# A change to a kernel

A Trainium2 kernel in raw Bass. Each change is traced through the code before it is run; then its result is given, and at the end why.

## The inputs

From the reference program:

~~~python
D_MODEL = 1024
BATCH = 1
SEQ = 1024
DEPTH = 2
GRID_W = 64
CTX_LEN = 256
W_CONV = D_MODEL
W_LRU = D_MODEL
W_EVEN = W_CONV + W_LRU
N_LRU_HEADS = 8
LRU_HEAD_DIM = W_LRU // N_LRU_HEADS
CONV_WIDTH = 31
CONV_PAD = (15, 15)
SHORT_CONV_WIDTH = 4
SHORT_CONV_PAD = (2, 1)
LRU_C = 8.0
W_POOL = 2 * D_MODEL
POOL_WINDOWS = (2, 4, 8, 16)
N_POOL_GROUPS = len(POOL_WINDOWS)
POOL_GROUP_DIM = W_POOL // N_POOL_GROUPS
N_EVEN = (DEPTH + 1) // 2
N_ODD = DEPTH // 2
RMS_EPS = 1e-6
LN_EPS = 1e-5
PLE_DIM = 256
N_MIXERS = 2
EPS = 1e-6
GLA_HEADS = 4
GLA_KEY_DIM = D_MODEL // 2
GLA_VAL_DIM = D_MODEL
GLA_DK = GLA_KEY_DIM // GLA_HEADS
GLA_DV = GLA_VAL_DIM // GLA_HEADS
GLA_GATE_RANK = 16
GLA_GATE_NORMALIZER = 16.0
GLA_CHUNK = 64
GLA_IN = 2 * GLA_KEY_DIM + 2 * GLA_VAL_DIM + GLA_GATE_RANK
FOX_HEADS = 16
FOX_WIDTH = D_MODEL
FOX_HD = FOX_WIDTH // FOX_HEADS
FOX_BLOCK = 128
FOX_IN = 4 * FOX_WIDTH + FOX_HEADS
N_GLA = (DEPTH + 1) // 2
N_FOX = DEPTH // 2
def setup_inputs(seed=0):
    out = dict(first_inputs(seed))
    for name, value in second_inputs(seed + 1).items():
        if name != "x":
            out[name + "_2"] = value
    return out
def setup_inputs(seed=0):
    import zlib
    import numpy as np
    out = dict(_drawn_inputs(seed))
    spreads = {}
    factors = {'ev_conv_b': 8.0,
     'ev_ln_g': 5.155,
     'ev_ln_b': 8.0,
     'ev_b_r': 8.0,
     'ev_b_i': 8.0,
     'od_scale': 2.907,
     'norm_mixer_2': 2.912,
     'gla_o_norm_2': 5.949,
     'fox_q_norm_2': 8.0,
     'fox_k_norm_2': 8.0,
     'ple_norm_2': 8.0,
     'final_norm_2': 2.715}
    for name, (base, spread) in spreads.items():
        noise = np.random.default_rng([zlib.crc32(name.encode()), seed]).standard_normal(out[name].shape)
        drawn = base * np.exp(spread * noise) if base else spread * noise
        out[name] = __import__('jax').numpy.asarray(drawn.astype(out[name].dtype))
    for name, factor in factors.items():
        out[name] = (out[name] * factor).astype(out[name].dtype)
    return out
~~~

## The kernel

This version passes the check below. Parts that the changes do not touch are left out, as marked.

~~~python
import numpy as np
import concourse.bass as bass
from concourse import mybir
F32, F32R, BF16 = mybir.dt.float32, mybir.dt.float32r, mybir.dt.bfloat16
ALU, ACT, AX = mybir.AluOpType, mybir.ActivationFunctionType, mybir.AxisListType
P = 128
D = 1024
T = 1024
C = 256
KT = D // P
TC = T + C
HALF = 512
TAPS, PAD = 31, 15
ROW = 64
CH = 64
DK, DV = 128, 256
FH = 64
LRU_C = 8.0
KB = 1024
# ... lines 20 to 64 left out
def build(nc, dram, out):
    base = (nc.sbuf_base + 31) // 32 * 32
    R0, R1, MISC = base + 32 * KB - 160, base + 96 * KB - 160, base + 160 * KB - 160
    assert MISC + 48 * KB <= nc.sbuf_usable_end, (MISC, nc.sbuf_usable_end)
    def sb(name, cols, at, dt=F32):
        return nc.alloc_sbuf_tensor_at("t_" + name, [P, cols], dt, offset=at)
    sems = {}
    def S(name):
        if name not in sems:
            sems[name] = nc.alloc_semaphore(name)
        return sems[name]
    wst = [sb(f"wst{i}", 1024, base + i * 4 * KB) for i in range(2)]
    wh = [sb(f"wh{i}", 1024, base + (2 + i) * 4 * KB, F32R) for i in range(2)]
    wl = [sb(f"wl{i}", 1024, base + (4 + i) * 4 * KB, F32R) for i in range(2)]
# ... lines 79 to 86 left out
    silc = sb("silc", 16, sm + 512)
# ... lines 88 to 102 left out
    h_hi, h_lo = sb("h_hi", 8192, R0, F32R), sb("h_lo", 8192, R0 + 32 * KB, F32R)
    y_hi, y_lo = sb("y_hi", 8192, R1, F32R), sb("y_lo", 8192, R1 + 32 * KB, F32R)
    xr = sb("xr", 8192, MISC)
    xs_ = sb("rs", 1024, MISC + 32 * KB)
# ... lines 107 to 109 left out
    ident, ones, heads = V("ident", 0, P), V("ones", 0, P), V("heads", 0, P)
    ps = nc.alloc_psum_tensor("ps", [P, 8, HALF], F32)
    def slot(s, cols=1024):
        return ps[:, 2 * s:2 * s + 2, :].rearrange("p a b -> p (a b)")[:, 0:cols]
# ... lines 114 to 116 left out
    def bank(b, lo=0, hi=HALF):
        return ps[:, b, lo:hi]
    def scratch(name, n, cols=1024):
        return nc.dram_tensor(name, [n * P, cols], F32, kind="Internal").ap()
# ... lines 121 to 135 left out
    def begin(eng, phase):
        k = PHASES.index(phase)
        if k:
            eng.wait_ge(S("phase_ended"), 3 * k)
    def end(eng):
        eng.sem_inc(S("phase_ended"), 1)
    hc_hi, hc_lo = sb("hc_hi", 2048, R1, F32R), sb("hc_lo", 2048, R1 + 8 * KB, F32R)
    L0 = R1 + 16 * KB
# ... lines 144 to 150 left out
    tt = [sb("tt0", TC, L0 + 7 * 5120), sb("tt1", TC, MISC + 32 * KB)]
    sg = sb("sg", T, L0 + 8 * 5120)
    acc1 = sb("acc1", T, L0 + 8 * 5120 + 4096)
    uc = sb("uc", 8192, MISC)
    XB0, XBC = 2, 2 + T + 1 + 2
    xbp = sb("xbp", XBC + C + 1, MISC + 32 * KB + 5120)
    upad = sb("upad", T + 2 * PAD, MISC + 32 * KB + 5120 + 5152)
    assert 4 * (XBC + C + 1) <= 5152 and 5120 + 5152 + 4 * (T + 2 * PAD) <= 16 * KB
    d_hi, d_lo = sb("d_hi", 4096, MISC, F32R), sb("d_lo", 4096, MISC + 16 * KB, F32R)
    gs = [sb(f"gs{i}", T, MISC + (32 + 4 * i) * KB) for i in range(2)]
    up = sb("up", 8 * 80, MISC + 40 * KB)
    pa, pb = sb("pa", 8 * 80, MISC + 40 * KB + 2560), sb("pb", 8 * 80, MISC + 40 * KB + 5120)
    qin, kin, kdec, cum, te = (sb(nm, T, MISC + 4 * i * KB) for i, nm in enumerate(["qin", "kin", "kdec", "cum", "te"]))
    vt = sb("vt", 2048, MISC + 20 * KB)
    kdt = sb("kdt", T, MISC + 28 * KB)
    att = sb("att", T, MISC + 32 * KB)
    st = sb("st", 2048, MISC + 36 * KB)
    cmask = sb("cmask", T, MISC + 44 * KB)
    alr = sb("alr", T, R1 + 60 * KB)
    osq = sb("osq", 2048, MISC)
    pair_buf = []
# ... lines 172 to 178 stand in the diff
    pth = [sb(f"pth{i}", HALF, R1 + (48 + 2 * i) * KB, F32R) for i in range(4)]
    ptl = [sb(f"ptl{i}", HALF, R1 + (56 + 2 * i) * KB, F32R) for i in range(4)]
    yf = sb("yf", 8192, R1)
    fz = [sb(f"fz{i}", T, MISC + 4 * i * KB) for i in range(4)]
    STEPS = [divmod(s, 8) for s in range(16)]
    UNITS = [(s, lo, min(lo + 4, t + 1)) for s, (_, t) in enumerate(STEPS) for lo in range(0, t + 1, 4)]
    UNITS_OF = [[q for q, un in enumerate(UNITS) if un[0] == s] for s in range(16)]
    NU = len(UNITS)
    def step_of(p, par, s):
        return (p, par, s) if s < 16 else (p + 1, 1 - par, s - 16)
    assert NU % 3 == 0 and NU % 4 == 0
    pf = sb("pf", 2048, R1 + 16 * KB)
    p_hi, p_lo = sb("p_hi", 2048, R1, F32R), sb("p_lo", 2048, R1 + 8 * KB, F32R)
    block_cm = nc.Block()
    block = block_cm.__enter__()
    modw = sb("modw", 16384, R1)
    ctxr = sb("ctxr", 2048, MISC + 32 * KB)
    squares = sb("squares", 10 * T, R0)
# ... lines 197 to 202 stand in the diff
        sp.dma_start(xr[:, :].rearrange("p (k t) -> p k t", k=KT),
                     dram["xT"].rearrange("(k p) t -> p k t", p=P)).then_inc(S("x_loaded"), 16)
        sp.dma_start(ctxr[:, :].rearrange("p (k t) -> p k t", k=KT),
                     dram["ctxT"].rearrange("(k p) t -> p k t", p=P)).then_inc(S("ctx_loaded"), 16)
        for c in range(NCHUNK):
            if c >= 4:
                sp.wait_ge(S("mod_used"), c - 3)
            sp.dma_start(modw[:, (c % 4) * 4096:(c % 4 + 1) * 4096],
                         dram["w_mod"][c * P:(c + 1) * P, :]).then_inc(S(f"mod_loaded{c % 4}"), 16)
        for s, (name, times, widths) in enumerate(STREAMS):
            total = sum(widths)
            with sp.Fori(0, times) as i:
                at = 0
                for j, w in enumerate(widths):
                    n = first[name] + j + i * len(widths)
                    sp.wait_ge(S("w_split"), n + 1)
                    sp.dma_start(wst[j % 2][:, 0:w],
                                 dram[name][bass.ds(i * P, P), at:at + w]).then_inc(S(f"w_loaded{j % 2}"), 16)
                    at += w
        sp.wait_ge(S("out_stored"), 16 * KT)
    @block.gpsimd
    def _(pool):
# ... lines 225 to 232 left out
        for name, times, widths in STREAMS:
            gla = name == "w_gla_in"
            with pool.Fori(0, times) as i:
                for j, w in enumerate(widths):
                    n = first[name] + j + i * len(widths)
                    if gla and j == 4:
# ... lines 239 to 247 left out
                    pool.wait_ge(S("w_used"), n + 1)
                    pool.sem_inc(S("pool_begun"), 1)
                    pool.tensor_copy(wh[j % 2][:, 0:w], wst[j % 2][:, 0:w]).then_inc(S("w_high"), 1)
# ... lines 251 to 254 left out
    def _(pe):
# ... lines 256 to 262 left out
        def wtile(s, kts=8, off=0):
            return [(wh[s][:, off + 128 * k:off + 128 * k + 128], wl[s][:, off + 128 * k:off + 128 * k + 128])
                    for k in range(kts)]
        def project(s, dst, hi, lo, kts=8, off=0, kt0=0, ready=None, chunks=None, start=True, stop=True,
                    ks=None):
            for k in ks or range(kts):
                w1, w2 = wtile(s, kts, off)[k]
                if ready:
                    ready(k)
                for c0, cn, o in chunks or [(0, HALF, dst[:, 0:HALF]), (HALF, HALF, dst[:, HALF:2 * HALF])]:
                    src = o[1:] if isinstance(o, tuple) else (hi, lo)
                    o = o[0] if isinstance(o, tuple) else o
                    stride = T if len(o.shape) and src[0] is not hc_hi else C
                    x1 = src[0][:, (kt0 + k) * stride + c0:(kt0 + k) * stride + c0 + cn]
                    x2 = src[1][:, (kt0 + k) * stride + c0:(kt0 + k) * stride + c0 + cn]
                    pe.matmul(o, w1, x1, start=start and k == 0, stop=False)
                    pe.matmul(o, w1, x2, start=False, stop=False)
                    last = pe.matmul(o, w2, x1, start=False, stop=stop and k == kts - 1)
            return last
        def take(name, i, j):
            per = len(next(w for nm, _, w in STREAMS if nm == name))
            pe.wait_ge(S("w_split"), first[name] + j + 3 + i * per)
        pe.wait_ge(S("vec_loaded"), 16)
        def stats(r, sums=xs_):
            pe.wait_ge(S("sq_ready"), r + 1)
            for b in range(2):
                last = pe.matmul(bank(6 + b), ones, sums[:, b * HALF:(b + 1) * HALF], start=True, stop=True)
            last.then_inc(S("stats"), 1)
        def hready(r):
            return lambda k: pe.wait_ge(S("h_ready"), 8 * r + k + 1)
        pe.sem_inc(S("w_used"), 2)
        stats(0, sq0)
# ... lines 295 to 311 stand in the diff
            j = 6 * q
            nm = "w_even_in"
            evac = lambda n: pe.wait_ge(S("e_evac"), 8 * h + n)
            used = lambda ins: ins.then_inc(S("w_used"), 1)
            full = lambda dst, c: [(0, HALF, dst[:, 0:HALF]), (HALF, HALF, dst[:, HALF:2 * HALF])] + \
                ([(0, C, (c, hc_hi, hc_lo))] if c is not None else [])
            evac(6)
            take(nm, i, j)
            used(project(j % 2, slot(0), h_hi, h_lo, chunks=full(slot(0), bank(6, 0, C)),
                         ready=lambda k: pe.wait_ge(S("h_ready"), k + 1)))
            evac(7)
            take(nm, i, j + 1)
            used(project((j + 1) % 2, slot(1), h_hi, h_lo))
            evac(8)
            take(nm, i, j + 2)
            used(project(j % 2, slot(2), h_hi, h_lo))
            take(nm, i, j + 3)
            pe.wait_ge(S("e_ul"), h + 1)
            for g, (sl, b, wait) in enumerate([(0, 7, lambda: evac(9)), (1, 6, lambda: pe.wait_ge(S("e_va"), h + 1)),
                                               (2, 7, lambda: evac(11)), (0, 6, lambda: evac(12))]):
                wait()
                w1 = wh[(j + 3) % 2][:, g * P:(g + 1) * P]
                w2 = wl[(j + 3) % 2][:, g * P:(g + 1) * P]
                for o, c0, cn in ((slot(sl)[:, 0:HALF], 0, HALF), (slot(sl)[:, HALF:T], HALF, HALF), (bank(b, 0, C), T, C)):
                    pe.matmul(o, w1, u_hi[:, c0:c0 + cn], start=True, stop=False)
                    pe.matmul(o, w1, u_lo[:, c0:c0 + cn], start=False, stop=False)
                    last = pe.matmul(o, w2, u_hi[:, c0:c0 + cn], start=False, stop=True)
# ... lines 339 to 341 left out
            take(nm, i, j + 4)
# ... lines 343 to 351 left out
        pe.wait_ge(S("w_used"), first["w_even_out"] + 2)
        end(pe)
        begin(pe, "even_out")
        for k in range(KT):
            for b in range(2):
                last = pe.matmul(bank(6 + b), ones, uc[:, k * T + b * HALF:k * T + (b + 1) * HALF],
                                 start=(k == 0), stop=(k == KT - 1))
        last.then_inc(S("ln_sum"), 1)
        def out_pair(nm, i, parts, ring, tiles):
            for q in range(2):
                pe.wait_ge(S(ring), 8 * out_pair.call[nm] + 2 * i + q + 1)
            j = 0
            for p_, (hi, lo, ready) in enumerate(parts):
                for q in range(2):
                    take(nm, i, j)
                    project(j % 2, slot(q), hi, lo, ready=ready if q == 0 else None, start=(p_ == 0),
                            stop=(p_ == len(parts) - 1)).then_inc(S("w_used"), 1)
                    j += 1
        out_pair.call = {"w_even_out": 0, "w_odd_out_a": 1, "w_odd_out_b": 2, "w_gla_out": 3, "w_fox_out": 4}
        for k in range(KT):
            pe.wait_ge(S("ln_sq"), k + 1)
            for b in range(2):
                last = pe.matmul(bank(6 + b), ones, tmp[k % 2][:, b * HALF:(b + 1) * HALF],
                                 start=(k == 0), stop=(k == KT - 1))
            last.then_inc(S("ln_var"), 1)
        with pe.Fori(0, 4) as i:
            out_pair("w_even_out", i, [(h_hi, h_lo, lambda k: pe.wait_ge(S("yb_loaded"), 32)),
                                       (y_hi, y_lo, lambda k: pe.wait_ge(S("ya_ready"), k + 1))], "x_added", 4)
        pe.wait_ge(S("w_used"), first["w_odd_in_a"] + 2)
        stats(1)
        end(pe)
        def odd_groups(part):
            nm = "w_odd_in_" + "ab"[part]
            def group(i):
# ... lines 386 to 396 stand in the diff
                    take(nm, i, 4 + 2 * j)
                    project(0, slot(a), h_hi, h_lo).then_inc(S("w_used"), 1)
                    act(10) if j == 0 else act(12) if j == 1 else yev(3 + j)
                    take(nm, i, 5 + 2 * j)
                    if j == 0:
                        pe.wait_ge(S("o_d"), 4 * g + 4)
                    project(1, slot(b), d_hi, d_lo, kts=4).then_inc(S("w_used"), 1)
            with pe.Fori(0, 2) as i:
                group(i)
            pe.wait_ge(S("w_used"), first["w_odd_out_" + "ab"[part]] + 2)
            end(pe)
        def out_phase(nm, ready, stat, after, operand=(y_hi, y_lo)):
            with pe.Fori(0, 4) as i:
                out_pair(nm, i, [(*operand, ready)], "x_added", 2)
            pe.wait_ge(S("w_used"), first[after] + 2)
# ... lines 412 to 418 stand in the diff
        begin(pe, "odd_b")
        odd_groups(1)
        begin(pe, "oout_b")
        out_phase("w_odd_out_b", None, 2, "w_gla_rank")
# ... lines 423 to 440 stand in the diff
            return last
        def gla_head(i):
            nm = "w_gla_in"
            pe.wait_ge(S("g_alr"), 1)
            pe.wait_ge(S("g_go"), i + 1)
            pe.wait_ge(S("a2_loaded"), 16 * i + 16)
            for b in range(2):
                last = pe.matmul(bank(6 + b), a2s[0:16, :],
                                 alr[0:16, b * HALF:(b + 1) * HALF], start=True, stop=True)
            last.then_inc(S("g_lg"), 1)
# ... lines 451 to 461 stand in the diff
                                 qin[:, b * P:(b + 1) * P], start=True, stop=True)
            last.then_inc(S("g_pe"), 1)
            for b in range(8):
                last = pe.transpose(slot(1)[:, b * P:(b + 1) * P], kdec[:, b * P:(b + 1) * P], ident)
            last.then_inc(S("g_pe"), 1)
            pe.wait_ge(S("g_kdt"), i + 1)
            for r in range(4):
                if r >= 2:
                    pe.wait_ge(S("g_st"), 16 * i + 4 * (r - 1) + 1)
                for c in range(4):
                    n = 4 * r + c
                    lo = 64 * (n % 2)
                    last = pe.matmul(kv_at(n), kdt[lo:lo + 64, (n // 2) * P:(n // 2 + 1) * P],
                                     vt[lo:lo + 64, (n // 2) * DV:(n // 2 + 1) * DV], start=True, stop=True)
# ... lines 476 to 479 left out
                if r in (1, 3):
                    for b in range(4 * (r // 2), 4 * (r // 2) + 4):
                        pe.wait_ge(S("g_st"), 16 * i + 2 * b + 2)
                        for v in range(2):
                            o = slot(v)[:, b * P:(b + 1) * P]
                            pe.matmul(o, vt[:, b * DV + v * P:b * DV + (v + 1) * P], att[:, b * P:(b + 1) * P],
                                      start=True, stop=False)
                            for c in range(2):
# ... lines 488 to 490 left out
                                last = pe.matmul(slot(v)[:, b * P + c * 64:b * P + c * 64 + 64],
                                                 st[:, (n % 8) * DV + v * P:(n % 8) * DV + (v + 1) * P],
# ... lines 493 to 495 left out
            take(nm, i, 4)
            project(0, slot(2), h_hi, h_lo).then_inc(S("w_used"), 1)
            pe.wait_ge(S("g_sq"), i + 1)
            for b in range(2):
                for v in range(2):
                    last = pe.matmul(bank(6 + b), ones, osq[:, v * T + b * HALF:v * T + (b + 1) * HALF],
                                     start=(v == 0), stop=(v == 1))
            last.then_inc(S("g_ss"), 1)
            take(nm, i, 5)
            pe.wait_ge(S("g_g0"), i + 1)
            project(1, slot(2), h_hi, h_lo).then_inc(S("w_used"), 1)
        with pe.Fori(0, 4) as i:
            gla_head(i)
        pe.wait_ge(S("w_used"), first["w_gla_out"] + 2)
        end(pe)
        begin(pe, "gout")
        out_phase("w_gla_out", None, 4, "w_ple_0")
        def ple(r):
            nm = f"w_ple_{r}"
            def two(i):
                for q in range(2):
# ... lines 517 to 519 left out
                    with_round(nm, m, 0)
                    project(0, slot(2 * q), p_hi, p_lo, kts=2).then_inc(S("w_used"), 1)
                    with_round(nm, m, 1)
                    project(1, slot(2 * q + 1), h_hi, h_lo, ready=hready(3 + 2 * r)).then_inc(S("w_used"), 1)
            def with_round(nm, m, j):
                pe.wait_ge(S("w_split"), first[nm] + j + 3 + m * 2)
            with pe.Fori(0, 4) as i:
                two(i)
# ... lines 528 to 536 stand in the diff
            project(j, slot(0), h_hi, h_lo, kts=4, kt0=4 * j, ready=lambda k, j=j: hready(4)(4 * j + k),
                    start=(j == 0), stop=(j == 1)).then_inc(S("w_used"), 1)
# ... lines 539 to 545 stand in the diff
                if n == min(at):
                    free()
                    take(nm, p, j)
                for k in at[n]:
                    last = project(j % 2, slot(3), h_hi, h_lo, ks=(k,))
                if n == max(at):
                    last.then_inc(S("w_used"), 1)
            if n in Q_AT:
                tile_part(0, Q_AT, lambda: None if first_pair else pe.wait_ge(S("f_g"), p))
            if n in K_AT:
                tile_part(1, K_AT, lambda: pe.wait_ge(S("f_nrm"), 2 * p + 1))
            if n in G_AT:
                tile_part(3, G_AT, lambda: pe.wait_ge(S("f_vl"), p + 1))
            if n in (7, 15):
                j = (n - 7) // 8
                pe.wait_ge(S("f_sq"), 2 * p + j + 1)
                b = pair_buf_of(project_pair.par)[("qh_f", "kh_f")[j]]
                for c in range(2):
# ... lines 564 to 576 stand in the diff
            B, (hh, t) = pair_buf[par], STEPS[s]
            rows = slice(64 * hh, 64 * hh + 64)
            if s == 0:
                pe.wait_ge(S("f_low"), 2 * p + 2)
            for q in UNITS_OF[s]:
                _, lo, hi = UNITS[q]
                pe.wait_ge(S("f_max"), NU * p + q + 1)
                o = bank(q % 3, 0, (hi - lo) * P)
                a, b = slice(t * P, (t + 1) * P), slice(lo * P, hi * P)
                pe.matmul(o, B["qh"][rows, a], B["kh"][rows, b], start=True, stop=False)
                pe.matmul(o, B["qh"][rows, a], B["kl"][rows, b], start=False, stop=False)
                last = pe.matmul(o, B["ql"][rows, a], B["kh"][rows, b], start=False, stop=hi <= t)
                if hi == t + 1:
                    last = pe.matmul(bank(q % 3, (hi - lo - 1) * P, (hi - lo) * P), idb[:, :], tri[:, :],
                                     start=False, stop=True)
                last.then_inc(S("f_qk"), 1)
        def turn(p, s):
            pe.wait_ge(S("f_prob"), 16 * p + s + 1)
            for q in UNITS_OF[s]:
                _, lo, hi = UNITS[q]
                pe.wait_ge(S("f_pt"), NU * p + q + 1)
                for b in range(lo, hi):
                    last = pe.transpose(bank(3 + q % 2, (b - lo) * P, (b - lo + 1) * P),
                                        lg[s % 2][:, b * P:(b + 1) * P], ident)
                last.then_inc(S("f_t"), 1)
        def values(p, par, s):
            B, (hh, t) = pair_buf[par], STEPS[s]
# ... lines 604 to 617 left out
        def attend(p, par, s, scored=True, project_next=True):
            c, cpar, cs = step_of(p, par, s)
            project_pair.par = 1 - cpar
            if project_next:
                project_pair(c + 1, cs, 0)
            turn(c, cs)
            if scored:
                scores(*step_of(p, par, s + 2))
            if project_next:
                project_pair(c + 1, cs, 1)
            if s:
                values(*step_of(p, par, s - 1))
        pe.sem_inc(S("f_t"), 3)
        pe.sem_inc(S("f_pv"), 4)
        project_pair.par = 0
        for it in range(16):
            for half in range(2):
                project_pair(0, it, half, first_pair=True)
# ... lines 636 to 639 left out
        def rest_and_first(p, par, last_next=True):
            for s in range(2, 18):
                attend(p, par, s, project_next=last_next or s < 16)
# ... lines 643 to 646 left out
        for s in range(2, 16):
            attend(7, 1, s, scored=s < 14, project_next=False)
        values(7, 1, 15)
        pe.wait_ge(S("f_pv"), 8 * NU + 4)
# ... lines 651 to 657 stand in the diff
    def _(act):
        line = Line(act, S("act_line"))
        A = act.activation
        def rsqrt(dst, src, n, eps):
            line(A(dst, src, ACT.Ln, bias=eps[:, 0:1], scale=1.0 / n))
            return A(dst, dst, ACT.Exp, scale=-0.5)
        def high(r):
            act.wait_ge(S("stats"), r["stat"] + 1)
            rsqrt(xs_[:, :], slot(3), D, eps6).then_inc(S("rs"), 1)
            if r.get("op") is None:
                return
            for k in range(KT):
                t = tmp[k % r["bufs"]]
                act.wait_ge(S("n_scaled"), 8 * r["op"] + k + 1)
                A(col(h_hi, k), t[:, :], ACT.Copy).then_inc(S("n_high"), 1)
        act.wait_ge(S("vec_loaded"), 16)
        act.wait_ge(S("consts"), 1)
        A(silc[:, :], V("c", 0, 16), ACT.Silu).then_inc(S("silc"), 1)
# ... lines 676 to 682 left out
            A(squares[:, (2 + k) * T:(2 + k) * T + C], ctxr[:, k * C:(k + 1) * C], ACT.Square).then_inc(S("c_sq"), 1)
        line(A(lt[0][:, :], V("lam", 0, 16), ACT.Abs))
        A(lt[0][:, :], lt[0][:, :], ACT.Exp, scale=-1.0).then_inc(S("lam_exp"), 1)
        act.wait_ge(S("stats"), 1)
# ... lines 687 to 695 stand in the diff
        end(act)
        begin(act, "even_in")
        act.sem_inc(S("e_evac"), 8)
        act.sem_inc(S("ga_stored"), 16)
        def even_head(h):
            w0 = first["w_even_in"] + 2
            wu = lambda n: act.wait_ge(S("w_used"), w0 + n + 6 * h)
            ev = lambda ins: ins.then_inc(S("e_evac"), 1)
            wu(1)
            act.wait_ge(S("e_u"), h + 1)
            A(xbp[:, XB0:XB0 + T], slot(0), ACT.Copy)
            ev(A(xbp[:, XBC:XBC + C], bank(6, 0, C), ACT.Copy))
            wu(3)
# ... lines 709 to 713 left out
            A(u_hi[:, :], u[:, :], ACT.Copy).then_inc(S("e_uh"), 1)
            act.wait_ge(S("e_lru"), h + 1)
            for g in range(4):
# ... lines 717 to 719 left out
                else:
                    wu(4)
# ... lines 722 to 724 left out
                ev(A(buf[:, T:TC], bank(b, 0, C), ACT.Sigmoid, bias=bias))
# ... lines 726 to 767 left out
        for k in range(KT):
# ... lines 769 to 771 left out
            A(col(y_hi, k), col(uc, k), ACT.Copy).then_inc(S("ya_high"), 1)
# ... lines 773 to 775 left out
            act.dma_start(col(xr, k), tile(dram["xT"], k)).then_inc(S("x_in"), 16)
# ... lines 777 to 785 left out
        def odd_groups(part):
            nm = "w_odd_in_" + "ab"[part]
            def group(i):
# ... lines 789 to 791 left out
                for j in range(4):
                    act.wait_ge(S("w_used"), w0 + j + 1 + i * 12)
# ... lines 794 to 800 left out
                for j in range(4):
                    act.wait_ge(S("w_used"), w0 + 5 + 2 * j + i * 12)
# ... lines 803 to 806 left out
            act.wait_ge(S("o_act"), 16 * part + 24)
# ... lines 808 to 833 left out
        begin(act, "odd_b")
        odd_groups(1)
        out_phase(2, "oout_b", {"stat": 2}, store=False)
        begin(act, "final1")
# ... lines 838 to 845 left out
        begin(act, "gla")
        act.wait_ge(S("w_used"), first["w_gla_in"] + 2)
        A(alr[0:16, :], slot(0)[0:16, :], ACT.Copy).then_inc(S("g_alr"), 1)
        def gla_head(i):
            wu = lambda n: act.wait_ge(S("w_used"), first["w_gla_in"] + 2 + n + 6 * i)
            act.dma_start(a2s[0:16, :], dram["a2"][bass.ds(i * 16, 16), :]).then_inc(S("a2_loaded"), 16)
# ... lines 852 to 857 left out
            A(te[:, :], cum[:, :], ACT.Exp, scale=1.0 / 16).then_inc(S("g_exp"), 1)
            A(kdec[:, :], cum[:, :], ACT.Exp, scale=-1.0 / 16).then_inc(S("g_exp"), 1)
            A(dec[:, :], cum[:, CH - 1::CH],
              ACT.Exp, scale=1.0 / 16).then_inc(S("g_exp"), 1)
# ... lines 862 to 870 stand in the diff
                line.go(A(att[r, :].rearrange("p (b c) -> p b c", b=8)[:, :, 64 * q:64 * q + 64],
                          slot(0)[r, :].rearrange("p (b c) -> p b c", b=8)[:, :, 64 * q:64 * q + 64], ACT.Copy))
            line.sync()
            act.sem_inc(S("g_att"), 1)
            act.wait_ge(S("g_pe"), 2 * i + 2)
            act.wait_ge(S("g_v"), 2 * i + 2)
            A(kdt[:, :], slot(1), ACT.Copy).then_inc(S("g_kdt"), 1)
# ... lines 878 to 880 left out
            wu(5)
# ... lines 882 to 884 left out
            rsqrt(cum[:, :], slot(3), DV, eps6).then_inc(S("g_rs"), 1)
            wu(6)
# ... lines 887 to 890 left out
        def p_load(r, layer):
            act.dma_start(pf[:, :].rearrange("p (k t) -> p k t", k=2),
                          dram["pT"][layer * 2 * P:(layer + 1) * 2 * P, :].rearrange("(k p) t -> p k t", p=P))\
                .then_inc(S("p_loaded"), 16)
        out_phase(3, "gout", {"stat": 4, "op": 3, "bufs": 3}, store=False)
        def ple(r, name):
            begin(act, name)
            p_load(r, r)
            nm = f"w_ple_{r}"
            def two(i):
                for q in range(2):
                    m = 2 * i + q
                    act.wait_ge(S("w_used"), first[nm] + 4 + 2 * m)
# ... lines 904 to 918 left out
        ple(0, "ple0")
        begin(act, "fox")
        act.wait_ge(S("f_min"), 1)
        r16 = slice(0, 16)
# ... lines 923 to 932 left out
        def pair_work(p, par, it):
            B = pair_buf[par]
            wu = lambda n: act.wait_ge(S("w_used"), first["w_fox_in"] + 2 + n + 4 * p)
            for j, (raw, sq, high_) in enumerate((("ql_f", "qh_f", "qh"), ("kl_f", "kh_f", "kh"))):
                if it == 3 + 4 * j:
                    wu(1 + j)
                    line(A(B[raw][:, :], slot(3), ACT.Copy))
                    A(B[sq][:, :], B[raw][:, :], ACT.Square).then_inc(S("f_sq"), 1)
                if it == 4 + 4 * j:
                    act.wait_ge(S("f_ss"), 2 * p + j + 1)
                    rsqrt(slot(3), slot(3), FH, eps6).then_inc(S("f_rs"), 1)
                if it == 5 + 4 * j:
                    act.wait_ge(S("f_nrm"), 2 * p + j + 1)
# ... lines 946 to 951 stand in the diff
                A(yf[:, bass.ds(p * T, T)], slot(3), ACT.Silu).then_inc(S("f_g"), 1)
        def expo(p, s):
            n = (STEPS[s][1] + 1) * P
            act.wait_ge(S("f_max"), NU * p + UNITS_OF[s][-1] + 4)
            A(lg[s % 2][:, 0:n], lg[s % 2][:, 0:n], ACT.Exp, bias=nmx[s % 2][:, 0:1], scale=-1.0,
              accum_out=psm[s % 2][:, 0:1]).then_inc(S("f_exp"), 1)
        def pt_high(p, s):
            for q in UNITS_OF[s]:
# ... lines 960 to 962 left out
                A(pth[q % 4][:, 0:n], bank(3 + q % 2, 0, n), ACT.Copy).then_inc(S("f_ph"), 1)
        def attend(p, par, s, more=True, next_pair=True):
            c, cpar, cs = step_of(p, par, s)
            if more:
                n, _, ns = step_of(p, par, s + 1)
# ... lines 968 to 974 left out
        for it in range(16):
            pair_work(0, 0, it)
# ... lines 977 to 981 left out
        def rest_and_first(p, par, last_next=True):
# ... lines 983 to 993 left out
        def y_high():
            for k in range(KT):
                A(col(h_hi, k), col(yf, k), ACT.Copy).then_inc(S("yf_high"), 1)
# ... lines 997 to 1004 left out
    def _(dve):
# ... lines 1006 to 1037 left out
        line(TT_(lt[2][:, :], lt[2][:, :], lt[0][:, :], ALU.mult))
        line(TS(lt[1][:, :], V("lam", 0, 16), -1.0, 0.0, ALU.mult, ALU.max))
        line(STT(out=lt[2][:, :], in0=lt[2][:, :], scalar=2.0, in1=lt[1][:, :], op0=ALU.mult, op1=ALU.add))
        line(TS(sp8[:, :], lt[2][:, :], LRU_C, None, ALU.mult))
# ... lines 1042 to 1048 stand in the diff
                line(STT(out=gsc[:, (2 * layer + v) * 8:(2 * layer + v + 1) * 8], in0=mv[:, layer, v, 8:16],
                         scalar=1.0, in1=V("norm_g", 8 * layer, 8), op0=ALU.add, op1=ALU.mult))
        mod_layer(0)
        def mod(layer, v, part, k):
            return modv[:, bass.ds(48 * layer + 2 * (8 * part + k) + v, 1)]
        dve.wait_ge(S("rs"), 1)
        for k in range(KT):
            if k >= 1:
                dve.wait_ge(S("n_high"), k)
                line(TT_(col(h_lo, k - 1), n_tmp[:, :], col(h_hi, k - 1).bitcast(F32), ALU.subtract))
# ... lines 1059 to 1062 left out
        line(TT_(col(h_lo, 7), n_tmp[:, :], col(h_hi, 7).bitcast(F32), ALU.subtract))
# ... lines 1064 to 1074 left out
        begin(dve, "even_in")
# ... lines 1076 to 1153 left out
        def residual(r, gate, name, last):
            if last:
                line(dve.memset(xs_[:, :], 0.0))
            def two(i):
                for q in range(2):
                    m = 2 * i + q
                    w = first[name] + 2 + (4 * i + 3 + q if name == "w_even_out" else 2 * i + q + 1)
                    dve.wait_ge(S("w_used"), w)
# ... lines 1162 to 1175 left out
        def normalize(stat, op, gain=None, layer=None):
            dve.wait_ge(S("rs"), stat + 1)
# ... lines 1178 to 1195 left out
        normalize(1, 1, layer=1)
        end(dve)
        def odd_groups(part):
            nm = "w_odd_in_" + "ab"[part]
            v3 = lambda t: t[:, :].rearrange("p (r c) -> p r c", c=80)
            for i in range(2):
                g = 2 * part + i
                w0 = first[nm] + 2 + 12 * i
                if i == 1:
                    dve.wait_ge(S("w_used"), w0)
# ... lines 1206 to 1229 left out
                for j in range(4):
                    dve.wait_ge(S("w_used"), w0 + 6 + 2 * j)
# ... lines 1232 to 1254 left out
        dve.wait_ge(S("rs"), 3)
# ... lines 1256 to 1274 left out
        def gla_head(i):
            wu = lambda n: dve.wait_ge(S("w_used"), first["w_gla_in"] + 2 + n + 6 * i)
# ... lines 1277 to 1306 left out
            for v, sem in enumerate(("g_g0", "g_g1")):
# ... lines 1308 to 1320 left out
        def ple(r, name):
# ... lines 1322 to 1342 left out
            else:
                dve.wait_ge(S("rs"), 8)
            end(dve)
        ple(0, "ple0")
        begin(dve, "fox")
        r16 = slice(0, 16)
        dve.wait_ge(S("w_used"), first["w_fox_in"] + 2)
# ... lines 1350 to 1360 left out
        def pair_work(p, par, it):
            B = pair_buf[par]
            for j, (raw, hi, lo) in enumerate((("ql_f", "qh", "ql"), ("kl_f", "kh", "kl"))):
                if it == 4 + 4 * j:
                    dve.wait_ge(S("f_rs"), 2 * p + j + 1)
                    STT(out=B[raw][:, :], in0=B[raw][:, :], scalar=gq[:, 0:1] if j == 0 else V("k_norm"),
                        in1=slot(3), op0=ALU.mult, op1=ALU.mult).then_inc(S("f_nrm"), 1)
# ... lines 1368 to 1374 stand in the diff
            hh, t = STEPS[s]
            for q in UNITS_OF[s]:
                _, lo, hi = UNITS[q]
                dve.wait_ge(S("f_qk"), NU * p + q + 1)
# ... lines 1379 to 1385 left out
                dve.tensor_tensor_reduce(lg[s % 2][:, lo * P:hi * P], bank(q % 3, 0, (hi - lo) * P),
# ... lines 1387 to 1394 left out
        def pt_low(p, s):
            for q in UNITS_OF[s]:
                m = (UNITS[q][2] - UNITS[q][1]) * P
                dve.wait_ge(S("f_ph"), NU * p + q + 1)
                TT_(ptl[q % 4][:, 0:m], bank(3 + q % 2, 0, m), pth[q % 4][:, 0:m].bitcast(F32), ALU.subtract)\
                    .then_inc(S("f_pt"), 1)
        def outputs(p, s):
            e = s // 4
            r = slice(64 * (e // 2), 64 * (e // 2) + 64)
# ... lines 1404 to 1407 left out
            TT_(y, bank(5)[r, :], y, ALU.mult).then_inc(S("f_y"), 1)
        def attend(p, par, s, more=True, next_pair=True):
# ... lines 1410 to 1422 left out
        for it in range(16):
# ... lines 1424 to 1427 left out
        def rest_and_first(p, par, last_next=True):
            for s in range(2, 18):
                attend(p, par, s, next_pair=last_next or s < 16)
# ... lines 1431 to 1441 left out
        begin(dve, "fout")
        for k in range(KT):
            dve.wait_ge(S("yf_high"), k + 1)
            TT_(col(h_lo, k), col(yf, k), col(h_hi, k).bitcast(F32), ALU.subtract).then_inc(S("yf_ready"), 1)
# ... lines 1446 to 1448 left out
        ple(1, "ple1")
        begin(dve, "end")
# ... lines 1451 to 1454 left out
def _tiles(w):
    k, m = w.shape
    return w.reshape(k // P, P, m // P, P).transpose(2, 1, 0, 3).reshape(m // P, P, k)
def _stream(*rounds):
    return np.ascontiguousarray(np.concatenate([np.concatenate(r, axis=1) for r in rounds], axis=0))
def _cols(v):
    return v.reshape(-1, P).T
# ... lines 1462 to 1467 stand in the diff
    gates = [np.concatenate([a[n][0, d, h] for d in range(2) for n in ("ev_w_r", "ev_w_i")], axis=1) for h in range(8)]
    s = {"w_even_in": _stream(*[[t for h in (2 * i, 2 * i + 1) for t in (xb[h], va[h], vg[h], gates[h], gb[h], ga[h])]
                                for i in range(4)])}
    wa, wb = _tiles(a["ev_w_out"][0][0:D]), _tiles(a["ev_w_out"][0][D:2 * D])
    s["w_even_out"] = _stream(*[[wb[2 * i], wb[2 * i + 1], wa[2 * i], wa[2 * i + 1]] for i in range(4)])
    w = _tiles(a["od_w_in"][0])
    grp = [_tiles(a["od_w_grp"][0, g]) for g in range(4)]
    for part in range(2):
        s["w_odd_in_" + "ab"[part]] = _stream(*[
            [w[4 * g + j] for j in range(4)] + [t for j in range(4) for t in (w[16 + 4 * g + j], grp[g][j])]
            for g in (2 * part, 2 * part + 1)])
        wo = _tiles(a["od_w_out"][0][part * D:(part + 1) * D])
        s["w_odd_out_" + "ab"[part]] = _stream(*[[wo[2 * i], wo[2 * i + 1]] for i in range(4)])
# ... lines 1481 to 1487 stand in the diff
    s["w_fox_in"] = _stream(*[[w[i], w[8 + i], w[16 + i], w[24 + i]] for i in range(8)])
    for n, src in (("w_gla_out", "gla_w_out_2"), ("w_fox_out", "fox_w_out_2")):
        w = _tiles(a[src][0])
        s[n] = _stream(*[[w[2 * i], w[2 * i + 1]] for i in range(4)])
# ... lines 1492 to 1499 stand in the diff
    t = np.arange(ROW)
    v = {
        "c": np.stack([_cols(a["c"][0]), _cols(a["c_ctx"])], axis=2).reshape(P, 16),
# ... lines 1503 to 1507 left out
        "o_norm": _cols(a["gla_o_norm_2"]), "q_norm": np.tile(a["fox_q_norm_2"], (1, 2)).T,
        "k_norm": np.tile(a["fox_k_norm_2"], (1, 2)).T,
        "b_f": np.concatenate([a["fox_b_f_2"][0], np.zeros(P - 16, f)])[:, None],
        "ple_norm": _cols(a["ple_norm_2"]), "final_norm": _cols(a["final_norm_2"]),
        "rcount": np.tile(np.concatenate([1.0 / (np.minimum(t + h, ROW) - np.maximum(t - h, 0))
                                          for h in (1, 2, 4, 8)]).astype(f), (P, 1)),
        "ident": np.eye(P, dtype=f), "ones": np.ones((P, P), f),
        "heads": np.kron(np.eye(2, dtype=f), np.ones((FH, FH), f)),
# ... lines 1516 to 1518 left out
    return np.ascontiguousarray(np.concatenate([v[name] for name in VEC], axis=1))
def kernel(**inputs):
    import concourse.bacc as bacc
    from concourse.bass_utils import run_bass_kernel_spmd
    a = {k: np.asarray(v) for k, v in inputs.items()}
    arrays = _streams(a)
    arrays["vec"] = _vectors(a)
    arrays["xT"] = np.ascontiguousarray(a["x"][0].T)
    arrays["ctxT"] = np.ascontiguousarray(a["ctx"][0].T)
    arrays["pT"] = np.ascontiguousarray(a["p_2"][:, 0].transpose(0, 2, 1).reshape(512, T))
    arrays["a2"] = np.ascontiguousarray(a["gla_w_a2_2"][0].reshape(16, 4, P).transpose(1, 0, 2).reshape(64, P))
    nc = bacc.Bacc("TRN2", target_bir_lowering=False, num_devices=1)
    dram = {n: nc.dram_tensor(n, v.shape, F32, kind="ExternalInput").ap() for n, v in arrays.items()}
# ... lines 1532 to 1535 left out
~~~

## The check

Each version is built for the chip and then run in the instruction-level simulator with its race detector on. The run must end, and the outputs must be finite and agree with the reference within bounds. A version can fail by a data race, a semaphore race, a deadlock, NaN or inf, wrong values, a read of memory that it has not written, or a refusal by the build. The simulator fills memory that was never written with NaN and refuses most reads of bytes that still belong to an earlier tile. The race detector takes semaphore waits and drains, with what follows from them, as order. Queue order serves between TensorE's matmuls and transposes, except in the row-tile case below; on another engine it does not order a compute instruction's write after an earlier compute instruction's read, whatever the distance. It also counts as data races, when nothing orders them, two engines on one PSUM bank and 32-partition quadrant, reads included; two matmuls from different row tiles of one tiling mode into one bank and quadrant; and two Pool instructions in which different Q7 cores both read or both write the same 16 partitions, the cores being counted from each operand's start partition. A wait on an engine's compute instruction covers its earlier compute instructions. Most reads of SBUF or PSUM bytes last written under another tensor's name are refused, padding included.

## Change 1, to the kernel above

~~~diff
--- before.py
+++ after.py
@@ -172,7 +172,7 @@
     for par in range(2):
         at = MISC + 24 * KB * par
         b = {nm: sb(f"{nm}{par}", T, at + 4 * KB * n, F32R) for n, nm in enumerate(["qh", "ql", "kh", "kl", "vh", "vl"])}
-        b |= {nm + "_f": sb(f"{nm}_f{par}", T, at + 4 * KB * n) for n, nm in enumerate(["qh", "ql", "kh", "kl"])}
+        b |= {nm + "_f": sb(f"{nm}_f{par}", T, at + 4 * KB * n) for n, nm in enumerate(["qh", "ql", "kh", "kl", "vh"])}
         pair_buf.append(b)
     negc = [sb(f"negc{i}", T, R1 + (32 + 4 * i) * KB) for i in range(2)]
     lg = [sb(f"lg{i}", T, R1 + (40 + 4 * i) * KB) for i in range(2)]
@@ -197,6 +197,7 @@
     sq0 = sb("sq0", T, MISC + 40 * KB)
     n_tmp = sb("n_tmp", T, MISC + 44 * KB)
     NCHUNK = 12
+    mrow = [sb(f"mrow{i}", HALF, MISC + 2 * i * KB) for i in range(2)]
     @block.sync
     def _(sp):
         sp.dma_start(vec[:, :], dram["vec"]).then_inc(S("vec_loaded"), 16)
@@ -295,17 +296,24 @@
         pe.wait_ge(S("cx_sq"), 1)
         pe.matmul(bank(5, 0, C), ones, cx_rs[:, :], start=True, stop=True).then_inc(S("cx_stats"), 1)
         pe.wait_ge(S("silc"), 1)
-        for c in range(NCHUNK):
-            pe.wait_ge(S(f"mod_loaded{c % 4}"), 16 * (c // 4 + 1))
-            for q in range(4):
-                m = 4 * c + q
-                layer, m = divmod(m, 24)
+        for c in range(NCHUNK + 1):
+            if c < NCHUNK:
+                pe.wait_ge(S(f"mod_loaded{c % 4}"), 16 * (c // 4 + 1))
+                if c >= 2:
+                    pe.wait_ge(S("mod_row"), c - 1)
                 for k in range(KT):
-                    at = (c % 4) * 4096 + q * 1024 + k * P
-                    last = pe.matmul(bank(layer, 2 * m, 2 * m + 2), modw[:, at:at + P],
-                                     silc[:, 2 * k:2 * k + 2], start=(k == 0), stop=(k == KT - 1))
-            last.then_inc(S("mod_used"), 1)
-        pe.wait_ge(S("mod_used"), NCHUNK)
+                    at = (c % 4) * 4096 + k * HALF
+                    last = pe.matmul(bank(2 + c % 2)[0:2, :], silc[:, 2 * k:2 * k + 2], modw[:, at:at + HALF],
+                                     start=(k == 0), stop=(k == KT - 1))
+                last.then_inc(S("mod_used"), 1)
+            if c >= 1:
+                pe.wait_ge(S("mod_row"), c)
+                layer, m = divmod(4 * (c - 1), 24)
+                for q in range(4):
+                    last = pe.transpose(bank(layer, 2 * (m + q), 2 * (m + q) + 2),
+                                        mrow[(c - 1) % 2][0:2, q * P:(q + 1) * P], ident[0:2, 0:2])
+                last.then_inc(S("mod_turned"), 1)
+        pe.wait_ge(S("mod_turned"), NCHUNK)
         end(pe)
         def even_head(i, q):
             h = 2 * i + q
@@ -386,11 +394,18 @@
                 g = 2 * part + i
                 act = lambda n: pe.wait_ge(S("o_act"), 8 * g + n)
                 yev = lambda n: pe.wait_ge(S("o_y"), 4 * g + n)
-                for j in range(4):
+                act(7)
+                yev(3)
+                take(nm, i, 1)
+                for k in range(KT):
+                    for j in range(2):
+                        last = project(j, slot(j), h_hi, h_lo, ks=(k,), ready=hready(1) if j == 0 and part == 0 else None)
+                        if k == KT - 1:
+                            last.then_inc(S("w_used"), 1)
+                for j in range(2, 4):
                     (act, yev)[j % 2](7 + j // 2 if j % 2 == 0 else 3 + j // 2)
                     take(nm, i, j)
-                    project(j % 2, slot(j), h_hi, h_lo, ready=hready(1) if j == 0 and part == 0 else None)\
-                        .then_inc(S("w_used"), 1)
+                    project(j % 2, slot(j), h_hi, h_lo).then_inc(S("w_used"), 1)
                 for j in range(4):
                     a, b = 2 * j % 4, (2 * j + 1) % 4
                     act((9, 11, 13, 14)[j])
@@ -412,7 +427,7 @@
             if stat is not None:
                 stats(stat)
             end(pe)
-        begin(pe, "odd_a")
+        pe.wait_ge(S("rs"), 2)
         odd_groups(0)
         begin(pe, "oout_a")
         out_phase("w_odd_out_a", None, None, "w_odd_in_b")
@@ -423,18 +438,19 @@
         begin(pe, "final1")
         stats(3)
         end(pe)
-        begin(pe, "gla")
+        pe.wait_ge(S("rs"), 4)
         for j in range(2):
             take("w_gla_rank", 0, j)
             project(j, slot(0), h_hi, h_lo, kts=4, kt0=4 * j, ready=lambda k, j=j: hready(2)(4 * j + k),
                     start=(j == 0), stop=(j == 1)).then_inc(S("w_used"), 1)
-        def transposed(s, dst, blocks=range(8)):
-            for blk in blocks:
+        def gla_values():
+            for blk in range(8):
+                o = bank(4 + blk // 2, blk % 2 * DV, (blk % 2 + 1) * DV)
                 for k in range(KT):
-                    w1, w2 = wtile(s)[k]
+                    c = slice(k % 4 * DV, (k % 4 + 1) * DV)
+                    w1, w2 = wh[k // 4][:, c], wl[k // 4][:, c]
                     x1 = h_hi[:, k * T + blk * P:k * T + (blk + 1) * P]
                     x2 = h_lo[:, k * T + blk * P:k * T + (blk + 1) * P]
-                    o = dst[:, blk * P:(blk + 1) * P]
                     pe.matmul(o, x1, w1, start=(k == 0), stop=False)
                     pe.matmul(o, x1, w2, start=False, stop=False)
                     last = pe.matmul(o, x2, w1, start=False, stop=(k == KT - 1))
@@ -451,11 +467,9 @@
             for j in range(2):
                 take(nm, i, j)
                 project(j, slot(j), h_hi, h_lo).then_inc(S("w_used"), 1)
-            take(nm, i, 2)
-            transposed(0, slot(2)).then_inc(S("w_used"), 1)
             take(nm, i, 3)
             pe.wait_ge(S("g_ab"), i + 1)
-            transposed(1, slot(3)).then_inc(S("w_used"), 1)
+            gla_values().then_inc(S("w_used"), 2)
             pe.wait_ge(S("g_kdec"), i + 1)
             for b in range(8):
                 last = pe.matmul(slot(0)[:, b * P:(b + 1) * P], kin[:, b * P:(b + 1) * P],
@@ -528,9 +542,9 @@
             pe.wait_ge(S("w_used"), (first["w_fox_gate"] if r == 0 else TILES) + 2)
             stats(5 + 2 * r)
             end(pe)
-        begin(pe, "ple0")
+        pe.wait_ge(S("rs"), 5)
         ple(0)
-        begin(pe, "fox")
+        pe.wait_ge(S("rs"), 6)
         pe.wait_ge(S("tri"), 4)
         for j in range(2):
             take("w_fox_gate", 0, j)
@@ -539,7 +553,7 @@
         pe.wait_ge(S("f_negc"), 1)
         def share(n, parts, at):
             return {at + k: range(k * n // parts, (k + 1) * n // parts) for k in range(parts)}
-        Q_AT, K_AT, V_AT, G_AT = share(8, 6, 0), share(8, 5, 9), share(8, 5, 17), share(8, 6, 24)
+        Q_AT, K_AT, V_AT, G_AT = share(8, 6, 0), share(8, 5, 9), share(8, 5, 17), share(8, 6, 26)
         def project_pair(p, it, half, first_pair=False):
             nm, n = "w_fox_in", 2 * it + half
             def tile_part(j, at, free):
@@ -564,13 +578,13 @@
                     last = pe.matmul(bank(6 + c), heads, b[:, c * HALF:(c + 1) * HALF], start=True, stop=True)
                 last.then_inc(S("f_ss"), 1)
             if n in V_AT:
-                if n == min(V_AT):
-                    pe.wait_ge(S("f_nrm"), 2 * p + 2)
-                    take(nm, p, 2)
-                for blk in V_AT[n]:
-                    last = transposed(0, slot(3), (blk,))
-                if n == max(V_AT):
-                    last.then_inc(S("w_used"), 1)
+                tile_part(2, V_AT, lambda: pe.wait_ge(S("f_nrm"), 2 * p + 2))
+            if n == 23:
+                pe.wait_ge(S("f_vraw"), p + 1)
+                raw = pair_buf_of(project_pair.par)["vh_f"]
+                for b in range(8):
+                    last = pe.transpose(slot(3)[:, b * P:(b + 1) * P], raw[:, b * P:(b + 1) * P], ident)
+                last.then_inc(S("f_vt"), 1)
         def pair_buf_of(par):
             return pair_buf[par]
         def scores(p, par, s):
@@ -651,7 +665,7 @@
         end(pe)
         begin(pe, "fout")
         out_phase("w_fox_out", lambda k: pe.wait_ge(S("yf_ready"), k + 1), 6, "w_ple_1", (h_hi, h_lo))
-        begin(pe, "ple1")
+        pe.wait_ge(S("rs"), 7)
         ple(1)
         begin(pe, "end")
     @block.scalar
@@ -687,9 +701,18 @@
         rsqrt(sq0[:, :], slot(3), D, eps6).then_inc(S("rs"), 1)
         act.wait_ge(S("cx_stats"), 1)
         rsqrt(cx_rs[:, :], bank(5, 0, C), D, eps6).then_inc(S("cx_rs"), 1)
+        def mod_row(c):
+            act.wait_ge(S("mod_used"), c + 1)
+            if c >= 2:
+                act.wait_ge(S("mod_turned"), c - 1)
+            A(mrow[c % 2][0:2, :], bank(2 + c % 2)[0:2, :], ACT.Copy).then_inc(S("mod_row"), 1)
+        for c in range(6):
+            mod_row(c)
         for k in range(KT):
             act.wait_ge(S("n_scaled"), k + 1)
             A(col(h_hi, k), n_tmp[:, :], ACT.Copy).then_inc(S("n_high"), 1)
+            if k < 6:
+                mod_row(6 + k)
         act.wait_ge(S("c_scaled"), 1)
         A(hc_hi[:, :], ctxr[:, :], ACT.Copy).then_inc(S("c_high"), 1)
         act.wait_ge(S("c_high"), 1)
@@ -862,9 +885,8 @@
             act.wait_ge(S("g_cl"), i + 1)
             A(kdec[:, :], kdec[:, :], ACT.Exp, scale=1.0 / 16).then_inc(S("g_exp"), 1)
             for v in range(2):
-                wu(3 + v)
-                A(vt[:, :].rearrange("p (b d) -> p b d", d=DV)[:, :, v * P:(v + 1) * P],
-                  slot(2 + v).rearrange("p (b d) -> p b d", d=P), ACT.Copy).then_inc(S("g_v"), 1)
+                wu(4)
+                A(vt[:, v * T:(v + 1) * T], slot(2 + v), ACT.Copy).then_inc(S("g_v"), 1)
             act.wait_ge(S("g_pe"), 2 * i + 1)
             for q in range(2):
                 r = slice(64 * q, 64 * q + 64)
@@ -946,6 +968,9 @@
                     A(B[high_][:, :], B[raw][:, :], ACT.Copy).then_inc(S("f_high"), 1)
             if it == 11:
                 wu(3)
+                A(B["vh_f"][:, :], slot(3), ACT.Copy).then_inc(S("f_vraw"), 1)
+            if it == 12:
+                act.wait_ge(S("f_vt"), p + 1)
                 A(B["vh"][:, :], slot(3), ACT.Copy).then_inc(S("f_high"), 1)
             if it == 15:
                 wu(4)
@@ -1042,7 +1067,7 @@
         line(TS(nsp8[:, :], lt[2][:, :], -LRU_C, None, ALU.mult))
         mv = modv[:, :].rearrange("p (l m v) -> p l v m", l=2, v=2)
         def mod_layer(layer):
-            dve.wait_ge(S("mod_used"), 6 * (layer + 1))
+            dve.wait_ge(S("mod_turned"), 6 * (layer + 1))
             for v in range(2):
                 line(TT_(mv[:, layer, v, :], bank(layer, 0, 48).rearrange("p (m v) -> p v m", v=2)[:, v, :],
                          V("mod_b", 24 * layer, 24), ALU.add))
@@ -1368,7 +1393,7 @@
                 if it == 5 + 4 * j:
                     dve.wait_ge(S("f_high"), 3 * p + j + 1)
                     TT_(B[lo][:, :], B[raw][:, :], B[hi][:, :].bitcast(F32), ALU.subtract).then_inc(S("f_low"), 1)
-            if it == 11:
+            if it == 12:
                 dve.wait_ge(S("f_high"), 3 * p + 3)
                 TT_(B["vl"][:, :], slot(3), B["vh"][:, :].bitcast(F32), ALU.subtract).then_inc(S("f_vl"), 1)
         def top(p, s):
@@ -1462,6 +1487,9 @@
 def _rank_tiles(w):
     t = _tiles(np.concatenate([w, np.zeros((D, P - w.shape[1]), np.float32)], axis=1))[0]
     return [t[:, 0:512], t[:, 512:1024]]
+def _by_row_tiles(w1, w2):
+    w = np.stack([w1.reshape(P, 8, P), w2.reshape(P, 8, P)], axis=2).reshape(P, 2, 1024)
+    return [w[:, 0], w[:, 1]]
 def _streams(a):
     w = _tiles(a["ev_w_in"][0])
     va, vg, ga, xb, gb = (w[8 * k:8 * k + 8] for k in range(5))
@@ -1481,7 +1509,8 @@
     w = a["gla_w_in_2"][0]
     s["w_gla_rank"] = _stream(_rank_tiles(w[:, 3072:3088]))
     w = _tiles(w[:, 0:3072])
-    s["w_gla_in"] = _stream(*[[w[i], w[4 + i], w[8 + 2 * i], w[9 + 2 * i], w[16 + 2 * i], w[17 + 2 * i]] for i in range(4)])
+    s["w_gla_in"] = _stream(*[[w[i], w[4 + i], *_by_row_tiles(w[8 + 2 * i], w[9 + 2 * i]), w[16 + 2 * i], w[17 + 2 * i]]
+                               for i in range(4)])
     w = a["fox_w_in_2"][0]
     s["w_fox_gate"] = _stream(_rank_tiles(w[:, 4096:4112]))
     w = _tiles(w[:, 0:4096])
@@ -1492,8 +1521,8 @@
     for r in range(2):
         wp, wg = _tiles(a["ple_proj_2"][r]), _tiles(a["ple_gate_2"][r])
         s[f"w_ple_{r}"] = _stream(*[[wp[m], wg[m]] for m in range(8)])
-    w = np.concatenate([_tiles(a["mod_w"][0]), _tiles(a["mod_w"][1])])
-    s["w_mod"] = _stream(*[[w[4 * c + q] for q in range(4)] for c in range(12)])
+    w = a["mod_w"].reshape(2, KT, P, 6, HALF)
+    s["w_mod"] = np.ascontiguousarray(w.transpose(0, 3, 2, 1, 4)).reshape(12 * P, KT * HALF)
     return s
 def _vectors(a):
     f = np.float32
~~~

### Trace

1. The hunks in order.
 - `b |= {...}`: an F32 name `vh_f` on the bytes of `vh`.
 - `mrow[0..1]`: two 512-column tensors at MISC and MISC+2 KB.
 - PE modulation loop: `silc` becomes stationary, rows go to banks 2 and 3, transposes go to bank `layer`; semaphores `mod_row`, `mod_turned`.
 - `odd_groups`: tiles 0 and 1 interleaved over k.
 - `begin(pe, ...)` replaced by waits on `rs` for odd_a, gla, ple0, fox and ple1.
 - `gla_values`: banks 4 to 7, both weight slots, `w_used` += 2.
 - Fox: `G_AT` moves to 26; V is projected, copied to `vh_f`, transposed at n=23; `f_vraw`, `f_vt`.
 - ACT: `mod_row(c)`, the `vt` copies, the `vh_f` copy, `vh` at it 12.
 - DVE: `mod_turned`, `vl` at it 12.
 - Host: `_by_row_tiles`, `w_gla_in`, `w_mod`.

2. Modulation semaphores. Does the loop close on itself? At c=0 PE does the matmuls, `mod_used`=1. At c=1 it does the matmuls into bank 3, waits `mod_row` 1, transposes chunk 0, `mod_turned`=1. At c=2 it waits `mod_row` 1 before bank 2 is rewritten. ACT row 2 waits `mod_used` 3 and `mod_turned` 1, both reached. At c=6 PE waits `mod_row` 5, then 6; rows 0 to 5 are copied by ACT before any `n_scaled` wait, so `mod_turned` reaches 6 and DVE's `mod_layer(0)` proceeds. At c=7 `mod_row` 7 comes after `n_scaled` 1, which DVE can give. At c=12 only the transposes of chunk 11 run, needing `mod_row` 12, supplied at k=5. No cycle.

3. Banks. Chunks 0 to 5 transpose into bank 0 (m = 0, 4, ..., 20) and chunks 6 to 11 into bank 1. DVE reads bank 0 after `mod_turned` 6, when PE writes only banks 1, 2 and 3. ACT reads bank 2+c%2 while PE writes the other one. No collision there. Each group starts and ends before the next in its bank, so a cleared written-bit harms no open sum, which agrees with the Trainium skill's PSUM page.

4. Modulation arithmetic. `w_mod` row block 6*layer+chunk holds k-major 512-column pieces, matching `(c % 4) * 4096 + k * HALF`. The result is 2 rows by 512; four transposes of [2,128] give columns 2(m+q) and 2(m+q)+1, the layout DVE reads as `(m v)`.

5. Placement of `mrow`. `xr = sb("xr", 8192, MISC)` covers MISC to MISC+32 KB. `mrow[0]` is MISC to MISC+2 KB and `mrow[1]` MISC+2 to MISC+4 KB. Together they are the 4 KB of `xr` column block k=0, in partitions 0 and 1. Is x still needed there? In this phase SP loads `dram["xT"]` into `xr` at the start (`x_loaded`). Other phase-one tensors are `ctxr` at MISC+32 KB, `sq0` at +40, `n_tmp` at +44, `squares` in R0 and `modw` filling R1. None of these is a second copy of x in the printed code.

6. Order of use. DVE runs `mod_layer(0)`, which waits `mod_turned` 6, and then `dve.wait_ge(S("rs"), 1)` and the k loop that forms `n_tmp` and increments `n_scaled`. The exact scaling lines, 1059 to 1062, are left out. However, the printed lines show the result: `n_tmp` for k is copied to `h_hi` and differenced to `h_lo`, so it is the normalized x of block k, and its input has to be x. The printed reload of `xr` (`x_in`) belongs to even_out, later. So block 0 is read from `xr` after `mod_turned` 6.

7. What is in those bytes then? `mod_turned` 6 requires `mod_row` 6, so ACT has executed `A(mrow[c % 2][0:2, :], ...)` for c = 0 to 5. Both halves of block 0 in partitions 0 and 1 were last written as `mrow0` and `mrow1`. The DVE read of `xr` block 0 over 128 partitions includes them. No rewrite under `xr` comes between: the SP load was finished before the statistics. The check refuses most reads of bytes last written under another tensor's name.

8. Would a race be met first? Rows 0 to 5 follow ACT's wait on `stats` 1. PE's `stats(0, sq0)` waits `sq_ready`, whose producer sums squares of x, so the earlier square reads should be ordered before `mrow`; their lines are left out. The DVE read follows rows 0 to 5 through `mod_row` and `mod_turned`. Row 6 waits `n_scaled` 1, after the block 0 read. The accesses are thus ordered, and the order guarantees the clobber rather than racing with it.

9. Interleaved odd tiles. `take(nm, i, 1)` waits for tile 1's split, which also covers tile 0; the two weight slots hold both. Slots 0 and 1 are distinct banks, and `act(7)` with `yev(3)` are the old waits. `w_used` rises twice in tile order. The extra early wait only delays tile 0.

10. Removed `begin` calls. `stats(1)`, `stats(3)`, `stats(4)`, `stats(5)`, `stats(6)` correspond to `rs` 2, 4, 5, 6 and 7, as ACT increments once after each. The `rs` increment follows ACT's read of slot 3, and the sums follow the residual work. `end(pe)` calls remain, so the phase counts stay at 3k.

11. GLA values. The host pairs give, for k=0 to 3, 256 columns each in tile 2, and k=4 to 7 in tile 3; `wh[k // 4]` with `k % 4 * DV` matches. Block 0 goes to bank 4 columns 0 to 255, block 7 to bank 7 columns 256 to 511. `vt[:, v*T:(v+1)*T]` from `slot(2+v)` gives block b at b*256, as the reader uses. Both ACT copies wait `wu(4)`, met by the increment of 2.

12. Fox. V ends at n=21, ACT copies at it 11, PE transposes at n=23 after `f_vraw`, ACT writes `vh` after `f_vt`, DVE forms `vl` at it 12, and G starts at n=26 behind `f_vl`. `vh_f` is written under its own name before PE reads it. G ends at n=31, and ACT waits for it at it 15. The ACT attend order is left out, so a cycle there cannot be excluded or claimed; it would come much later anyway.

13. Weighing. The `mrow` buffers sit on live `xr` bytes, and the semaphores force six row copies before the normalization of block 0. This is met in the first phase on every schedule. The forecast is a refused read of `xr` bytes that hold `mrow` data; without that rule the values for features 0 and 1 would be wrong. The remaining doubt is the unseen scaling lines and any unseen race on the same bytes.

Verdict before the run: it reads memory that it has not written, or goes out of bounds (chance of passing: 5 in 100).

### Result

The version read memory that it had not written, or went out of bounds.

~~~text
RuntimeError: Attempt to read data for sbuf tensor t_xr_85 (id: 42) accessed memory that's potentially conflicting with
  - t_mrow0_177 (line 70, 
~~~

## Trying a fix

Steps 5 to 7 found this fault: the message's `t_xr_85` (id 42) is `xr` at MISC, and `t_mrow0_177` is `mrow[0]` on its first 2 KB; the list of conflicts is cut. A repair needs 4 KB holding nothing live until chunk 11 is transposed: column block 7 of `h_lo`, written last, plus one wait.

~~~diff
--- before.py
+++ after.py
@@ -198,5 +198,5 @@
     n_tmp = sb("n_tmp", T, MISC + 44 * KB)
     NCHUNK = 12
-    mrow = [sb(f"mrow{i}", HALF, MISC + 2 * i * KB) for i in range(2)]
+    mrow = [sb(f"mrow{i}", HALF, R0 + (60 + 2 * i) * KB) for i in range(2)]
     @block.sync
     def _(sp):
@@ -1086,4 +1086,5 @@
                 .then_inc(S("n_scaled"), 1)
         dve.wait_ge(S("n_high"), 8)
+        dve.wait_ge(S("mod_turned"), NCHUNK)
         line(TT_(col(h_lo, 7), n_tmp[:, :], col(h_hi, 7).bitcast(F32), ALU.subtract))
         dve.sem_inc(S("h_ready"), 8)
~~~

`squares` ends at R0+40 KB and `modw` starts at R0+64 KB, so R0+60 to R0+64 KB is clear of both. The new wait orders PE's last reads of `mrow` before DVE writes `h_lo` block 7; chunk 11 needs only `n_scaled` 6, so no cycle forms. Risks are an unprinted tensor there and later faults hidden so far, chiefly the fox order and the dropped `begin` calls. Passing is likely. Chance of passing: 76 in 100.

The patched version passed the check.

The run confirms that the overlap was the fault; the patched version was not run on a chip. It cures the fault: `mrow` no longer lies on live x. The added wait is needed, since `n_high` 8 does not cover PE's transposes of chunk 11. In exchange, block 7 of `h_lo` now waits for all of PE's modulation transposes. That no left-out tensor is live at R0+60 KB was likely, not read from printed lines.

## Why change 1 failed

The deciding rule comes from the check as given: most reads of bytes last written under another tensor's name are refused. Before the change PE's matmuls put the modulation straight into bank `layer`, with no staging buffer in SBUF, so nothing printed in this phase wrote over x. The reader is likely the left-out DVE scaling of block 0.

A chip would be harmed too (not run), if the left-out scaling reads block 0 as the printed lines imply: x features 0 and 1 would be replaced by modulation rows before normalization, giving wrong values without an error.

The trace in hindsight. Steps 5 to 7 decided it, and they hold. Step 6 inferred the reader from printed neighbours, since the scaling lines are left out; step 8 rested on left-out square lines, and step 12 left the ACT attend order open. The first result settles only which fault was reported first. The patched version keeps the change's fox, GLA and `rs` lines, so the check finds no cycle or race there; that says nothing of a chip.

To carry over. When a change adds a staging buffer at a fixed address, list every tensor over those bytes. Check that the last use of the data each one holds at that point is ordered before the first new write, and that the buffer's last read is ordered before the next write of their data. A tensor on those bytes may be written and read again after that.
